# A change to a kernel

A Trainium2 kernel in raw Bass. Each change is traced through the code before it is run; then its result is given, and at the end why.

## The inputs

From the reference program:

~~~python
D_MODEL = 1024
BATCH = 1
SEQ = 256
DEPTH = 2
GRID_W = 64
CTX_LEN = 256
N_MIXERS = 2
EPS = 1e-6
MLA_HEADS = 16
Q_LORA = 512
KV_LORA = 256
QK_NOPE = 64
QK_ROPE = 32
V_HEAD = 64
ROPE_THETA = 10000.0
Q_BLOCK = 128
SSD_EXPAND = 2
SSD_INNER = SSD_EXPAND * D_MODEL
SSD_HEADDIM = 64
SSD_HEADS = SSD_INNER // SSD_HEADDIM
SSD_GROUPS = 4
SSD_STATE = 128
SSD_CONV = 5
SSD_CONV_DIM = SSD_INNER + 2 * SSD_GROUPS * SSD_STATE
SSD_IN_DIM = SSD_INNER + SSD_CONV_DIM + 2 * SSD_HEADS
CHUNK = 128
FFN_HIDDEN = ((8 * D_MODEL // 3 + 255) // 256) * 256
kernel_name = "hybrid_mla_ssd_diffusion_block"
_drawn_inputs = setup_inputs
def setup_inputs(seed: int = 0) -> dict:
    key = jax.random.key(seed)
    ks = jax.random.split(key, 32)
    NA = (DEPTH + 1) // 2
    NB = DEPTH // 2
    f32 = jnp.float32
    nrm = lambda k, shape, s: jax.random.normal(k, shape, f32) * s
    gain = lambda k, shape: 1.0 + 0.02 * jax.random.normal(k, shape, f32)
    dt0 = jnp.exp(jax.random.uniform(ks[22], (NB, 2, SSD_HEADS), f32, math.log(1e-3), math.log(1e-1)))
    return {
        "x": nrm(ks[0], (BATCH, SEQ, D_MODEL), 1.0),
        "c": nrm(ks[1], (BATCH, D_MODEL), 1.0),
        "ctx": nrm(ks[2], (BATCH, CTX_LEN, D_MODEL), 1.0),
        "c_ctx": nrm(ks[3], (D_MODEL,), 1.0),
        "ada_w": nrm(ks[4], (DEPTH, D_MODEL, 6 * D_MODEL), D_MODEL ** -0.5),
        "ada_b": nrm(ks[5], (DEPTH, 6 * D_MODEL), 0.02),
        "norm_mix": gain(ks[6], (DEPTH, D_MODEL)),
        "norm_ffn": gain(ks[7], (DEPTH, D_MODEL)),
        "ffn_w1": nrm(ks[8], (DEPTH, D_MODEL, FFN_HIDDEN), D_MODEL ** -0.5),
        "ffn_w3": nrm(ks[9], (DEPTH, D_MODEL, FFN_HIDDEN), D_MODEL ** -0.5),
        "ffn_w2": nrm(ks[10], (DEPTH, FFN_HIDDEN, D_MODEL), FFN_HIDDEN ** -0.5),
        "mla_w_in": nrm(ks[11], (NA, D_MODEL, Q_LORA + KV_LORA + QK_ROPE), D_MODEL ** -0.5),
        "mla_q_norm": gain(ks[12], (NA, Q_LORA)),
        "mla_w_uq": nrm(ks[13], (NA, Q_LORA, MLA_HEADS * (QK_NOPE + QK_ROPE)), Q_LORA ** -0.5),
        "mla_kv_norm": gain(ks[14], (NA, KV_LORA)),
        "mla_w_ukv": nrm(ks[15], (NA, KV_LORA, MLA_HEADS * (QK_NOPE + V_HEAD)), KV_LORA ** -0.5),
        "mla_w_o": nrm(ks[16], (NA, MLA_HEADS * V_HEAD, D_MODEL), (MLA_HEADS * V_HEAD) ** -0.5),
        "ssd_w_in": nrm(ks[17], (NB, D_MODEL, SSD_IN_DIM), D_MODEL ** -0.5),
        "ssd_conv_w": nrm(ks[18], (NB, SSD_CONV, SSD_CONV_DIM), SSD_CONV ** -0.5),
        "ssd_conv_b": nrm(ks[19], (NB, SSD_CONV_DIM), 0.02),
        "ssd_dt_bias": dt0 + jnp.log(-jnp.expm1(-dt0)),
        "ssd_a_log": jnp.log(jax.random.uniform(ks[20], (NB, 2, SSD_HEADS), f32, 1.0, 16.0)),
        "ssd_d": gain(ks[21], (NB, SSD_HEADS)),
        "ssd_norm": gain(ks[23], (NB, SSD_INNER)),
        "ssd_w_o": nrm(ks[24], (NB, SSD_INNER, D_MODEL), SSD_INNER ** -0.5),
        "final_norm": gain(ks[25], (D_MODEL,)),
    }
def setup_inputs(seed=0):
    import zlib
    import numpy as np
    out = dict(_drawn_inputs(seed))
    spreads = {}
    factors = {'norm_mix': 4.543,
     'norm_ffn': 2.882,
     'mla_q_norm': 8.0,
     'mla_kv_norm': 8.0,
     'ssd_conv_b': 25.156,
     'ssd_d': 64.0,
     'ssd_norm': 36.174,
     'final_norm': 8.308}
    for name, (base, spread) in spreads.items():
        noise = np.random.default_rng([zlib.crc32(name.encode()), seed]).standard_normal(out[name].shape)
        drawn = base * np.exp(spread * noise) if base else spread * noise
        out[name] = __import__('jax').numpy.asarray(drawn.astype(out[name].dtype))
    for name, factor in factors.items():
        out[name] = (out[name] * factor).astype(out[name].dtype)
    return out
~~~

## The kernel

This version passes the check below. Parts that the changes do not touch are left out, as marked.

~~~python
import numpy as np
D = 1024
CTX = 256
LAT = 256
TOK = CTX + LAT
KD = D // 128
HEADS = 16
ROPE = 32
QKD = 96
KQ = 512 // 128
KKV = 256 // 128
HID = 2816
KH = HID // 128
SH = 32
# ... lines 15 to 28 left out
TAB = {"ident": 0, "gt": 128, "lt": 256, "le": 384, "ge": 512, "swap": 640, "cos": 768, "sin": 1024}
NTAB = 1280
IN = 0
VB = IN + 7
HP = VB + 2
WO = HP + 16
F0 = WO + 8
G0 = F0 + 2 * KH
BC = G0 + 3 * KD
# ... lines 38 to 41 left out
F1 = SO + 2 * KD
G1 = F1 + 2 * KH
NBLK = G1 + 3 * KD
# ... lines 45 to 50 left out
RING = 4
CB_BANK = (7, 0)
PT_BANK = (5, 6, 2)
def g0(m):
    return G0 + 3 * m
def block_cols():
    cols = [1024] * NBLK
    for n in range(HP, HP + 16):
        cols[n] = 512
# ... lines 60 to 67 stand in the diff
NORM_K = [8, 2, 4, 8, 8, 16, 8, 8]
SPLIT = {3: (5, 6, 7), 4: (7,)}
NB = [sum(k for v, k in enumerate(NORM_K[:w]) if v not in SPLIT and v != 2) for w in range(len(NORM_K) + 1)]
DONE = [len([v for v in range(w) if v not in SPLIT]) for w in range(len(NORM_K) + 1)]
def pooled(w):
    return NORM_K[w] - len(SPLIT[w]) if w in SPLIT else NORM_K[w] - 1
USED = [len([v for v in range(w) if v not in (0, 5) and v not in SPLIT]) for w in range(len(NORM_K) + 1)]
SQ = [sum(pooled(v) if v in SPLIT else NORM_K[v] for v in range(w) if v not in (0, 5)) for w in range(len(NORM_K) + 1)]
SHARED = (0, 5, 6)
# ... lines 77 to 80 left out
HALF = ((1, 0, CTX), (0, CTX, TOK))
# ... lines 82 to 85 left out
def program(nc, a, out):
# ... lines 87 to 91 left out
    MUL, ADD, SUB = ALU.mult, ALU.add, ALU.subtract
    ds = bass.ds
    with ExitStack() as fixed:
# ... lines 95 to 98 left out
        X = sb("residual", [128, KD, TOK])
        raw = [sb(f"raw{i}", [128, 1024]) for i in range(RING)]
        wh = [sb(f"w_hi{i}", [128, 1024], f32r) for i in range(RING)]
        wl = [sb(f"w_lo{i}", [128, 1024], f32r) for i in range(RING)]
# ... lines 103 to 114 left out
        bank = [fixed.enter_context(nc.psum_tensor(f"bank{i}", [128, 512], f32)) for i in range(8)]
        def tabv(name, n=128):
            return tab[:, TAB[name]:TAB[name] + n]
        with ExitStack() as ph:
            astart = sb("ada_start", [128, ADA0, 1024], f32, ph)
        with ExitStack() as ph:
            Hmh, Hml = (sb(f"mla_h_{p}", [128, KD, TOK], f32r, ph) for p in ("hi", "lo"))
            Oh, Ol = Hmh, Hml
# ... lines 123 to 125 left out
            kf = sb("k_heads", [128, 4, TOK], f32, ph)
            cnh, cnl = (sb(f"c_normed_{p}", [128, KQ + KKV, TOK], f32r, ph) for p in ("hi", "lo"))
            qf = sb("q_heads", [128, 6, TOK], f32, ph)
            qr = sb("q_rope", [128, TOK], f32, ph)
            rope_c, rope_s = (sb(f"rope_{p}", [128, LAT], f32, ph) for p in ("cos", "sin"))
# ... lines 131 to 136 left out
            def halves(O, j, u, r):
                return O[64 * u:64 * u + 64, ds(j, 1), :].rearrange("p o (s h t) -> p (o s) h t", s=2, h=2)[:, :, r, :]
        with ExitStack() as ph:
            H0h, H0l = (sb(f"ffn0_h_{p}", [128, KD, TOK], f32r, ph) for p in ("hi", "lo"))
            U0h, U0l = (sb(f"ffn0_hidden_{p}", [128, KH, TOK], f32r, ph) for p in ("hi", "lo"))
# ... lines 142 to 147 left out
                H1h, H1l = (sb(f"ssd_h_{p}", [128, KD, TOK], f32r, ph2) for p in ("hi", "lo"))
# ... lines 149 to 163 left out
                Hyh, Hyl = (sb(f"y_{p}", [128, KI, LAT], f32r, ph2) for p in ("hi", "lo"))
# ... lines 165 to 173 left out
            H2h, H2l = (sb(f"ffn1_h_{p}", [128, KD, LAT], f32r, ph) for p in ("hi", "lo"))
            U1h, U1l = (sb(f"ffn1_hidden_{p}", [128, KH, LAT], f32r, ph) for p in ("hi", "lo"))
            yout = sb("y_out", [128, KD, LAT], f32, ph)
        raw_loaded = [sem(f"raw_loaded{i}") for i in range(RING)]
        w_hi, w_lo, w_used = sem("w_hi"), sem("w_lo"), sem("w_used")
# ... lines 179 to 191 left out
        q_nope, q_raw, q_ctx, q_perm, rope_part, q_rope = (sem(x) for x in ("q_nope", "q_raw", "q_ctx", "q_swapped", "rope_part", "q_roped"))
        cq_lo, kr_cp, q_rcp = sem("cq_lo"), sem("kr_copied"), sem("q_rcp")
        k_mm, k_out, v_out, v_mm = sem("k_mm"), sem("k_out"), sem("v_out"), sem("v_mm")
        dt_cp, dt_tr = sem("dt_copied"), sem("dt_turned")
        s_mm, maxed, nmax, exp_done, rcp, p_norm = (sem(x) for x in ("scores_mm", "maxed", "negmax", "exp_done", "sum_inv", "p_norm"))
        pt_mm, pt_out, o_mm, o_hi, o_lo = (sem(x) for x in ("pt_mm", "pt_out", "o_mm", "o_hi_", "o_lo_"))
# ... lines 198 to 216 left out
        def _(sp):
            def load(n, s, dst_cols, src):
                if late(n, RING):
                    sp.wait_ge(w_lo, n - RING + 1)
                sp.dma_start(raw[s % RING][:, 0:dst_cols], src).then_inc(raw_loaded[s % RING], 16)
# ... lines 222 to 273 left out
            def both(j, u):
# ... lines 275 to 321 left out
        def _(pool):
# ... lines 323 to 341 left out
            def over_rms_half(w):
                for h, (_, c0, c1) in enumerate(HALF):
                    b = 2 * (w - 3) + h
                    pool.wait_ge(h_inv, b + 1)
                    for k in range(1, KD, 2):
                        if k >= 5:
                            pool.wait_ge(h_lo, 8 * b + k - 3)
                        nc.gpsimd.tensor_tensor(T[:, 6 + k // 2 % 2, c0:c1], X[:, k, c0:c1], T[:, 5, c0:c1], MUL).then_inc(h_nx, 1)
            over_rms(0, lambda k: X[:, k, :], 0, TOK)
            accumulate(2, TOK)
            def scale_probs(i):
                P = P2[i % 2]
                pool.wait_ge(rcp, 3 * i + 1)
                nc.gpsimd.tensor_tensor(P[:, 0, :], P[:, 0, :], rs_[:, 0:1].to_broadcast([128, 512]), MUL).then_inc(p_norm, 1)
                pool.wait_ge(rcp, 3 * i + 2)
                nc.gpsimd.tensor_tensor(P[:, 1, :], P[:, 1, :], rs_[:, 1:2].to_broadcast([128, 512]), MUL).then_inc(p_norm, 1)
                pool.wait_ge(rcp, 3 * i + 3)
                nc.gpsimd.tensor_tensor(P[:, 2, :].rearrange("p (a k) -> p a k", a=2), P[:, 2, :].rearrange("p (a k) -> p a k", a=2),
                                        rs_[:, 2:4].unsqueeze(2).to_broadcast([128, 2, 256]), MUL).then_inc(p_norm, 1)
# ... lines 361 to 368 left out
            pool.wait_ge(w_used, BC)
# ... lines 370 to 374 left out
            def weigh_x(e):
                g, d_ = divmod(e, 2)
                for s, (tt, row) in enumerate(STATE_TILES[d_]):
# ... lines 378 to 380 left out
                    nc.gpsimd.tensor_tensor(
                        xsf[i % 6].rearrange("p (h d) -> p h d", d=64),
                        xtok[:, tt, GW * g:GW * g + GW].rearrange("p (h d) -> p h d", d=64),
                        per_head(w6[:, row, GH * g:GH * g + GH], 64), MUL).then_inc(xs_f, 1)
            def mask_forward(m):
# ... lines 386 to 388 left out
                nc.gpsimd.tensor_tensor(mk[:, 0, :, :], tabv("le").unsqueeze(1).to_broadcast([128, GH, 128]),
                                        per_head(dtA[:, 2 + c, GH * g:GH * g + GH], 128), MUL).then_inc(mk_f, 1)
            def backward(m):
# ... lines 392 to 394 left out
                nc.gpsimd.tensor_tensor(
                    T[:, 4:6, :].rearrange("p a (h q) -> p (a h) q", q=128),
                    cbb[:, 4 * c + g, :].unsqueeze(1).to_broadcast([128, GH, 128]),
                    per_head(dt[:, 2 + c, 32 + GH * g:32 + GH * g + GH], 128), MUL).then_inc(gb, 1)
            def skip(m):
# ... lines 400 to 402 left out
                nc.gpsimd.tensor_tensor(
                    T[:, 7, :].rearrange("p (h d) -> p h d", d=64),
                    xtok[:, 2 + c, GW * g:GW * g + GW].rearrange("p (h d) -> p h d", d=64),
                    per_head(rows[:, 128 + GH * g:128 + GH * g + GH], 64), MUL).then_inc(dx, 1)
# ... lines 407 to 416 left out
            pool.wait_ge(w_used, SO)
# ... lines 418 to 441 left out
        def _(act):
            A = nc.scalar.activation
            def hi(n, s):
                if isinstance(n, int) and n >= NBLK:
                    return
                act.wait_ge(raw_loaded[s % RING], 4 * (n - s % RING) + 16)
                if late(n, RING):
                    act.wait_ge(w_used, n - RING + 1)
                c = COLS[s]
                A(wh[s % RING][:, 0:c], raw[s % RING][:, 0:c], ACT.Copy).then_inc(w_hi, 1)
# ... lines 452 to 476 left out
            def his_half(w, h, ks, hdst, gn, shift):
                m, c0, c1 = HALF[h]
                b = 2 * (w - 3) + h
                for k in ks:
# ... lines 481 to 483 left out
                    else:
# ... lines 485 to 488 left out
                        A(hdst[:, k, c0:c1], v, ACT.Copy).then_inc(h_hi, 1)
# ... lines 490 to 551 left out
            both = [(1, 0, CTX), (0, CTX, TOK)]
# ... lines 553 to 555 left out
            his_shared(0, both, lambda k, c0, c1: Hmh[:, k, c0:c1], lambda k, m: gain[0][:, k, m:m + 1], lambda k, m: mod[0][:, k, m:m + 1])
# ... lines 557 to 559 left out
            for t in range(7):
                act.wait_ge(w_used, IN + t + 1)
                if t == 2:
                    A(kf[64:96, 0, :], bank[0][64:96, :], ACT.Copy).then_inc(proj_out, 1)
                elif t < 2:
                    square(1, t, bank[t % 2][:, :])
                    A(cq[:, t, :], bank[t % 2][:, :], ACT.Copy).then_inc(proj_out, 1)
                else:
                    k = t - 3
                    square(2, k, bank[t % 2][:, :])
                    A(cnh[:, KKV + k, :], bank[t % 2][:, :], ACT.Copy, scale=par[:, PAR["q_norm"] + k:PAR["q_norm"] + k + 1]).then_inc(proj_out, 1)
                hi(IN + t + RING, IN + t + RING)
# ... lines 572 to 575 left out
                if t == 5:
                    for b in range(1, 4):
                        A(kf[64:96, b, :], kf[64:96, 0, :], ACT.Copy).then_inc(kr_cp, 1)
            for g in range(8):
                if g < 7:
                    act.wait_ge(v_mm, g + 1)
                else:
                    act.wait_ge(w_used, VB + 2)
                A(v[:, g // 2, 512 * (g % 2):512 * (g % 2) + 512], bank[2 + g % 4][:, :], ACT.Copy).then_inc(v_out, 1)
                if g == 2:
                    act.wait_ge(ones_set, 4)
                    act.wait_ge(sum_done, DONE[2] + 1)
# ... lines 588 to 606 stand in the diff
                        act.wait_ge(rope_part, 2 * g)
                    A(qr[:, :], banks[0][:, :], ACT.Copy).then_inc(q_raw, 1)
                    act.wait_ge(q_raw, g + 1)
                    if h >= 4:
                        act.wait_ge(s_mm, 3 * (h - 2))
                    for u in range(4):
                        A(qf[64:96, q_slot(h + u), 0:CTX], qr[32 * u:32 * u + 32, 0:CTX], ACT.Copy).then_inc(q_ctx, 1)
                else:
                    h += 2 if kind == "B" else 0
                    act.wait_ge(w_used, HP + b + 1)
                    if h >= 6:
                        act.wait_ge(s_mm, 3 * (h - 4))
                    for u in range(2):
                        A(qf[0:64, q_slot(h + u), :], banks[0][64 * u:64 * u + 64, :], ACT.Copy).then_inc(q_nope, 1)
                if b + 4 < 16 + 4:
                    hi(HP + b + 4, HP + b + 4)
# ... lines 623 to 637 left out
                          bias=nm[:, 2 + t:3 + t], scale=q_scale[:, t:t + 1], accum_out=ssum[:, 2 + t:3 + t]).then_inc(exp_done, 1)
            def pt_split(i, p):
                act.wait_ge(pt_mm, 3 * i + p + 1)
                if i:
                    act.wait_ge(o_mm, i)
                b = bank[PT_BANK[p]]
                if p < 2:
                    dst, src = PT[:, 0:4, 128 * p:128 * p + 128], b[:, :].rearrange("p (k q) -> p k q", q=128)
                else:
# ... lines 647 to 671 stand in the diff
            for m in range(5):
                hi(WO + m + RING, WO + m + RING)
                squares(3, m, 0, 0)
            norm_halves(3, F0 + 1, 5, H0h, lambda k, m: gain[1][:, k, m:m + 1], lambda k, m: mod[0][:, 24 + k, m:m + 1])
            def hidden(j, g, u, nt, U, n, s):
                act.wait_ge(w_used, n + 1)
                if late(g, 2):
                    act.wait_ge(hid_f, g - 1)
                A(T[:, u, 0:nt], bank[2 + 2 * u][:, 0:nt], ACT.Silu).then_inc(silu_done, 1)
                hi(n + 4, s + 4)
                hi(n + 5, s + 5)
                act.wait_ge(hid_f, g + 1)
                A(U[:, ds(j, 1), :].rearrange("p o t -> p (o t)"), T[:, 2 + u, 0:nt], ACT.Copy).then_inc(hid_hi, 1)
# ... lines 685 to 690 left out
            for m in range(7):
                for n in range(g0(m), g0(m + 1)):
                    hi(n + RING, n + RING)
# ... lines 694 to 697 left out
            def conv(t, n, s, u, kind):
                seg = slice(1, 2) if kind == "C" else slice(0, 2)
                o = bank[2 + t if kind == "B" and t >= 2 else u]
                act.wait_ge(w_used, n + 1)
                if late(t, 2):
                    act.wait_ge(conv_tap, 4 * t - 4)
                if kind == "C":
                    A(up[:, u, 1, 2:258], o[:, 256:512], ACT.Copy).then_inc(conv_up, 1)
                else:
                    A(up[:, u, :, 2:258], o[:, :].rearrange("p (s t) -> p s t", s=2), ACT.Copy).then_inc(conv_up, 1)
# ... lines 708 to 722 left out
                if kind == "B":
                    act.wait_ge(conv_y, t + 1)
                    A(BT[:, t, :], T[:, 2 + u, 256:512], ACT.Copy).then_inc(bt_cp, 1)
            for t in range(8):
                conv(t, BC + t, BC + t, t % 2, "BC"[t // 4])
            act.wait_ge(w_used, DT + 1)
            A(dtT[:, :], bank[4][0:64, :], ACT.Copy).then_inc(dt_cp, 1)
# ... lines 730 to 745 left out
            with act.Fori(0, 4) as i:
                for u in range(4):
                    act.wait_ge(w_used, ZS + 4 * i + u + 1)
# ... lines 749 to 758 left out
            def start_state(e):
# ... lines 760 to 762 left out
                A(hst[:, e % 2, 0, :], bank[0][:, :], ACT.Copy).then_inc(st_cp, 1)
# ... lines 764 to 812 left out
        def _(dve):
            V = nc.vector
            def lo(n, s):
                if isinstance(n, int) and n >= NBLK:
                    return
                dve.wait_ge(w_hi, n + 1)
                c = COLS[s]
                V.tensor_tensor(wl[s % RING][:, 0:c], raw[s % RING][:, 0:c], wh[s % RING][:, 0:c].bitcast(f32), SUB).then_inc(w_lo, 1)
# ... lines 821 to 823 left out
            def norm(w, src, nk, groups, gn, hdst, ldst, shift, between=lambda k: None):
# ... lines 825 to 838 left out
                def low(k):
                    dve.wait_ge(nhi, b + k + 1)
                    if shared and k % 2:
                        V.tensor_tensor(ldst(k, t0, t1), T[:, 6 + k // 2 % 2, 0:t1 - t0], hdst(k, t0, t1).bitcast(f32), SUB).then_inc(nlo, 1)
# ... lines 843 to 875 left out
            def matvec(v, r, buf, prod, layer, t):
# ... lines 877 to 879 left out
                for s, (dst, done) in enumerate(((prod[:, :], vec_out), (buf, vec_used))):
                    m = mod[layer][:, ds(t, 1), s:s + 1].rearrange("p t s -> p (t s)")
                    V.scalar_tensor_tensor(dst, buf, 1.0, crow[:, s, :], MUL, MUL, accum_out=m).then_inc(done, 1)
# ... lines 883 to 889 left out
            def gains(which, layer, chunk, name, ready, groups, k):
                dve.wait_ge(ready, groups)
                g = par[:, PAR[name] + 8 * layer:PAR[name] + 8 * layer + 8]
                V.scalar_tensor_tensor(gain[which][:, :, :], mod[layer][:, 8 * chunk:8 * chunk + 8, :], 1.0,
                                       g.unsqueeze(2).to_broadcast([128, 8, 2]), ADD, MUL).then_inc(mod_done, 1)
# ... lines 895 to 907 left out
            both = [(1, 0, CTX), (0, CTX, TOK)]
# ... lines 909 to 913 left out
            for t in range(7):
                if t >= 3:
                    k = t - 3
                    dve.wait_ge(proj_out, t + 1)
                    V.scalar_tensor_tensor(cnl[:, KKV + k, :], bank[t % 2][:, :], par[:, PAR["q_norm"] + k:PAR["q_norm"] + k + 1],
                                           cnh[:, KKV + k, :].bitcast(f32), MUL, SUB).then_inc(cq_lo, 1)
                lo(IN + t + RING, IN + t + RING)
                if t == 2:
                    dve.wait_ge(inputs_in, 32)
                    dve.wait_ge(proj_out, 3)
                    V.tensor_tensor(rtmp[64:96, :], bank[0][96:128, CTX:TOK], tab[96:128, TAB["sin"]:TAB["sin"] + LAT], MUL).then_inc(kr_part, 1)
                    V.tensor_tensor(kf[64:96, 0, CTX:TOK], kf[64:96, 0, CTX:TOK], tab[64:96, TAB["cos"]:TAB["cos"] + LAT], MUL).then_inc(kr_part, 1)
                    dve.wait_ge(kr_part, 2)
                    V.tensor_tensor(kf[64:96, 0, CTX:TOK], kf[64:96, 0, CTX:TOK], rtmp[64:96, :], ADD).then_inc(kr_done, 1)
# ... lines 928 to 935 left out
            for v in range(len(VEC_IN), VEC_HEADS):
                if v == VEC_HEADS - 1:
# ... lines 938 to 940 left out
                    V.tensor_scalar(q_neg[:, :], q_scale[:, :], -1.0, None, MUL).then_inc(q_rcp, 1)
                matvec_mla(v)
            lo(VB + 4, VB + 4)
            lo(VB + 5, VB + 5)
            bias(0, 16, 24, 8)
            def rotate(g, b):
                h = 4 * g
                dve.wait_ge(q_raw, g + 1)
                if g:
# ... lines 950 to 956 stand in the diff
                for u in range(4):
                    r = slice(32 * u, 32 * u + 32)
                    V.tensor_tensor(qf[64:96, q_slot(h + u), CTX:TOK], rope_c[r, :], rope_s[r, :], ADD).then_inc(q_rope, 1)
            def maxes(i, p):
                dve.wait_ge(s_mm, 3 * i + p + 1)
                c = slice(p, p + 1) if p < 2 else slice(2, 4)
                if p < 2:
                    V.tensor_reduce(mx[:, c], bank[p][:, :], AX.X, ALU.max).then_inc(maxed, 1)
                else:
                    V.tensor_reduce(mx[:, c], bank[4][:, :].rearrange("p (a k) -> p a k", a=2), AX.X, ALU.max).then_inc(maxed, 1)
                dve.wait_ge(maxed, 3 * i + p + 1)
                for at in range(c.start, c.stop):
                    tok = (at + 2) % 4
                    V.tensor_tensor(nm[:, at:at + 1], mx[:, at:at + 1], q_neg[:, tok:tok + 1], MUL).then_inc(nmax, 1)
            def inverse(i, p):
                dve.wait_ge(exp_done, 4 * i + (1, 2, 4)[p])
                if late(i, 1):
# ... lines 974 to 1001 stand in the diff
            maxes(0, 1)
            inverse(0, 0)
# ... lines 1004 to 1012 stand in the diff
                for src, c0, c1 in groups:
                    x = X[:, ds(m, 1), c0:c1].rearrange("p o t -> p (o t)")
                    b0 = c0 - groups[0][1]
                    ins = V.scalar_tensor_tensor(x, bank[u][:, b0:b0 + c1 - c0],
                                                 mod[layer][:, ds(8 * chunk + m, 1), src], x, MUL, ADD)
                ins.then_inc(added, 1)
            def add_half(ready, count, m, o, h, layer, chunk):
                dve.wait_ge(ready, count)
                src, c0, c1 = HALF[h]
                V.scalar_tensor_tensor(X[:, m, c0:c1], o[:, 0:256], mod[layer][:, 8 * chunk + m, src:src + 1],
                                       X[:, m, c0:c1], MUL, ADD).then_inc(added, 1)
            def norm_halves(w, n, base, lat_outs, used, gn, hdst, ldst, shift):
# ... lines 1025 to 1031 left out
                def value(h, k):
# ... lines 1033 to 1035 left out
                    V.scalar_tensor_tensor(T[:, 2 + k // 2 % 2, c0:c1], X[:, k, c0:c1], gn(k, m), T[:, 5, c0:c1], MUL, MUL).then_inc(h_nv, 1)
                def low(h, k):
# ... lines 1038 to 1040 left out
                    if k % 2:
                        V.tensor_tensor(ldst[:, k, c0:c1], T[:, 6 + k // 2 % 2, c0:c1], hk, SUB).then_inc(h_lo, 1)
                    else:
                        V.scalar_tensor_tensor(ldst[:, k, c0:c1], T[:, 2 + k // 2 % 2, c0:c1], shift(k, m), hk, ADD, SUB).then_inc(h_lo, 1)
                if len(S) == 3:
                    add_half(w_used, used, 5, lat_outs[0], 1, layer, chunk)
# ... lines 1047 to 1050 left out
                if len(S) == 3:
                    add_half(w_used, used + 1, 6, lat_outs[1], 1, layer, chunk)
                low(0, 0)
                low(0, 1)
                lo(n, n)
# ... lines 1056 to 1058 left out
                lo(n + 1, n + 1)
                add_half(w_used, used + 2, 7, lat_outs[-1], 1, layer, chunk)
# ... lines 1061 to 1063 left out
                lo(n + 2, n + 2)
                low(0, 6)
                low(0, 7)
                dve.wait_ge(added, base + 2 * len(S))
                inverse(1)
                value(1, 0)
                for k in range(0, KD, 2):
                    if k + 2 < KD:
                        value(1, k + 2)
# ... lines 1073 to 1079 stand in the diff
            bias(0, 24, 40, 24)
            gains(1, 0, 4, "norm_ffn", vec_bias, 2, 2)
            for i, m in enumerate(SPLIT[3]):
                add_half(half_out, i + 1, m, bank[1 + i], 0, 0, 2)
            norm_halves(3, F0 + 1, 5, (bank[4], bank[5], bank[0]), WO + 6, lambda k, m: gain[1][:, k, m:m + 1],
                        H0h, H0l, lambda k, m: mod[0][:, 24 + k, m:m + 1])
            def hidden(j, g, u, nt, Uh, Ul, n, s):
                lo(n + 4, s + 4)
                dve.wait_ge(w_used, n + 2)
# ... lines 1089 to 1091 left out
                V.tensor_tensor(T[:, 2 + u, 0:nt], bank[3 + 2 * u][:, 0:nt], T[:, u, 0:nt], MUL).then_inc(hid_f, 1)
                lo(n + 5, s + 5)
                dve.wait_ge(hid_hi, g + 1)
                V.tensor_tensor(Ul[:, ds(j, 1), :].rearrange("p o t -> p (o t)"), T[:, 2 + u, 0:nt],
                                Uh[:, ds(j, 1), :].rearrange("p o t -> p (o t)").bitcast(f32), SUB).then_inc(hid_lo, 1)
# ... lines 1097 to 1124 left out
            def conv(t, n, s, u, kind):
# ... lines 1126 to 1128 left out
                for r in range(1, 5):
                    if r > 1:
                        dve.wait_ge(conv_tap, 4 * t + r - 1)
                    V.scalar_tensor_tensor(acc, up[:, u, seg, r:r + 256], par[:, ds(PAR["conv_w"] + 5 * t + r, 1)],
                                           acc, MUL, ADD).then_inc(conv_tap, 1)
# ... lines 1134 to 1149 left out
            V.scalar_tensor_tensor(V_[:, 1, :], V_[:, 0, :], -1.0, V_[:, 0, :], MUL, ALU.max).then_inc(dt_dve, 1)
# ... lines 1151 to 1166 left out
            V.tensor_tensor(V_[:, 4, :], V_[:, 4, :], V_[:, 5, :], MUL).then_inc(dt_dve, 1)
            dve.wait_ge(dt_dve, 9)
            V.tensor_tensor(V_[:, 4, :], V_[:, 4, :], V_[:, 2, :], MUL).then_inc(dt_dve, 1)
# ... lines 1170 to 1172 left out
            V.scalar_tensor_tensor(dtA[:, :, :], dt[:, :, :], -1.0, rows[:, 64:128].unsqueeze(1).to_broadcast([128, 4, 64]), MUL, MUL).then_inc(dt_dve, 1)
# ... lines 1174 to 1182 left out
            V.tensor_tensor(w6[:, 0:4, :].rearrange("p s h -> p (s h)"), et[:, 0:128], dt[:, 0:2, :].rearrange("p t h -> p (t h)"), MUL).then_inc(w6_done, 1)
            V.tensor_tensor(w6[:, 4, :], et[:, 128:160], dt[:, 2, 0:32], MUL).then_inc(w6_done, 1)
            V.tensor_tensor(w6[:, 5, :], et[:, 160:192], dt[:, 3, 32:64], MUL).then_inc(w6_done, 1)
            dve.wait_ge(cb_mm, 2)
            for c in range(2):
                for dst, name in ((cbf, "le"), (cbb, "ge")):
                    V.tensor_tensor(dst[:, 4 * c:4 * c + 4, :], bank[CB_BANK[c]][:, :].rearrange("p (g q) -> p g q", q=128),
                                    tabv(name).unsqueeze(1).to_broadcast([128, GROUPS, 128]), MUL).then_inc(cb_done, 1)
# ... lines 1191 to 1195 left out
            def states(e):
# ... lines 1197 to 1202 left out
                V.tensor_tensor(heads64(T[:, 6, :]), heads64(bank[0][:, :]), per_head(dtot), MUL).then_inc(st_dec, 1)
# ... lines 1204 to 1207 left out
            def carried(e):
                g, d_ = divmod(e, 2)
                for z in range(2):
# ... lines 1211 to 1214 left out
                    if d_ == 0:
                        if g >= 2:
                            dve.wait_ge(yt_mm, 2 * g - 2)
                        V.tensor_tensor(heads64(y), src, ec, MUL).then_inc(off_rd, 1)
                    else:
# ... lines 1220 to 1222 left out
                        V.tensor_tensor(heads64(T[:, 6, :]), src, ec, MUL).then_inc(off_rd, 1)
# ... lines 1224 to 1235 left out
            def decayed(m):
# ... lines 1237 to 1240 left out
                V.tensor_tensor(W[:, m % 2, :, :], E[:, :, :], T[:, 2:4, :].rearrange("p a (h q) -> p (a h) q", q=128), MUL).then_inc(wf, 1)
# ... lines 1242 to 1247 left out
            def gate(m):
# ... lines 1249 to 1251 left out
                V.tensor_tensor(z, bank[5][:, :].rearrange("p (f q) -> p f q", q=128), z, MUL).then_inc(yt_done, 1)
# ... lines 1253 to 1297 left out
            for k in range(KD):
                V.scalar_tensor_tensor(yout[:, k, :], X[:, k, CTX:TOK], par[:, PAR["final"] + k:PAR["final"] + k + 1],
                                       T[:, 5, 0:LAT], MUL, MUL).then_inc(out_done, 1)
        @block.tensor
        def _(pe):
            mm = nc.tensor.matmul
            def three(o, lh, ll, rh, rl, first, final):
                mm(o, lh, rl, start=first, stop=False)
                mm(o, lh, rh, start=False, stop=False)
                return mm(o, ll, rh, start=False, stop=final)
            def tile(n, s, o, h, l, k0, nk, first, final):
                pe.wait_ge(w_lo, n + 1)
# ... lines 1310 to 1314 left out
            def pair(n, outs, h, l, nk, per, base):
                pe.wait_ge(w_lo, n + 2 * per)
                for k in range(nk):
# ... lines 1318 to 1320 left out
                    for i, o in enumerate(outs):
                        sl = (n + per * i + r) % RING
                        last = three(o, wh[sl][:, w], wl[sl][:, w], h(k), l(k), k == 0, k == nk - 1)
                        if k == nk - 1 and i == 0:
                            last.then_inc(w_used, per)
                last.then_inc(w_used, per)
# ... lines 1327 to 1336 left out
            def turn():
                nc.tensor.transpose(bank[7][:, 256:384], arow[:, :], tabv("ident")).then_inc(row_tr, 1)
# ... lines 1339 to 1347 left out
            def half_pair(w, n, outs, hh_, hl_, h):
                _, c0, c1 = HALF[h]
                pe.wait_ge(w_lo, n + 2)
                for k in range(KD):
                    pe.wait_ge(h_lo, 8 * (2 * (w - 3) + h) + k + 1)
                    ws = slice(128 * k, 128 * k + 128)
                    for i, o in enumerate(outs):
                        sl = (n + i) % RING
                        last = three(o[:, c0:c1], wh[sl][:, ws], wl[sl][:, ws], hh_[:, k, c0:c1], hl_[:, k, c0:c1], k == 0, k == KD - 1)
                        if h and k == KD - 1:
                            last.then_inc(w_used, 1)
# ... lines 1359 to 1366 left out
            def norm_sum(w, n):
                b, K = SQ[w], NORM_K[w]
                pe.wait_ge(root, DONE[w])
                pe.wait_ge(sq_used, b + K - 1 - USED[w])
                mm(bank[NORM_BANK[w]][:, 0:n], ones[:, :], T[:, ACC[w], 0:n], start=True, stop=False)
                pe.wait_ge(sq_ready, b + K)
                mm(bank[NORM_BANK[w]][:, 0:n], ones[:, :], T[:, (b + K - 1) % 2, 0:n], start=False, stop=True).then_inc(sum_done, 1)
# ... lines 1374 to 1395 left out
            for t in range(1, 7):
# ... lines 1397 to 1404 left out
                if t >= 2:
                    tile(IN + t, IN + t, bank[t % 2][:, :], lambda k: Hmh[:, k, :], lambda k: Hml[:, k, :], 0, 8,
                         True, True).then_inc(w_used, 1)
# ... lines 1408 to 1413 left out
            pe.wait_ge(w_lo, VB + 2)
            pe.wait_ge(nlo, NB[2])
            for g in range(8):
                if g >= 4:
                    pe.wait_ge(v_out, g - 3)
                tk, c = slice(128 * (g // 2), 128 * (g // 2) + 128), slice(512 * (g % 2), 512 * (g % 2) + 512)
                for k in range(KKV):
                    sl = (VB + k) % RING
                    last = three(bank[2 + g % 4][:, :], cnh[:, k, tk], cnl[:, k, tk], wh[sl][:, c], wl[sl][:, c], k == 0, k == KKV - 1)
                    if g == 7:
                        last.then_inc(w_used, 1)
                if g < 7:
                    last.then_inc(v_mm, 1)
                if g == 0:
# ... lines 1428 to 1431 left out
                    for t in range(4):
                        tt = slice(128 * t, 128 * t + 128)
                        mm(bank[6][:, t:t + 1], T[:, ACC[2], tt], ones[:, 0:1], start=True, stop=False)
                        last = mm(bank[6][:, t:t + 1], T[:, (b + KQ - 1) % 2, tt], ones[:, 0:1], start=False, stop=True)
                    last.then_inc(sum_done, 1)
            def k_tile(b, half, o):
                sl = (HP + b) % RING
                pe.wait_ge(w_lo, HP + b + 1)
                for k in range(KKV):
                    w = slice(256 * half + 128 * k, 256 * half + 128 * k + 128)
                    last = three(o[:, :], wh[sl][:, w], wl[sl][:, w], cnh[:, k, :], cnl[:, k, :], k == 0, k == KKV - 1)
                last.then_inc(w_used if half else k_mm, 1)
            def q_tile(b, o):
                pe.wait_ge(cq_lo, KQ)
                tile(HP + b, HP + b, o[:, :], lambda k: cnh[:, KKV + k, :], lambda k: cnl[:, KKV + k, :], 0, KQ, True, True).then_inc(w_used, 1)
# ... lines 1447 to 1453 stand in the diff
                    pe.wait_ge(q_ctx, i + 1)
                    pe.wait_ge(q_rope, i + 1)
                    pe.wait_ge(k_out, i + 1)
                if i:
                    pe.wait_ge(exp_done, 4 * i - 3 + p + (p == 2))
                q = q_slot(i)
                if p < 2:
                    qs = slice(CTX + 128 * p, CTX + 128 * p + 128)
                    last = mm(bank[p][:, :], qf[0:QKD, q, qs], kf[0:QKD, i % 4, :], start=True, stop=True)
                else:
                    for t in range(2):
                        qs = slice(128 * t, 128 * t + 128)
                        last = mm(bank[4][:, 256 * t:256 * t + 256], qf[0:QKD, q, qs], kf[0:QKD, i % 4, 0:CTX], start=True, stop=True)
                last.then_inc(s_mm, 1)
            def transpose_probs(i, p):
                P = P2[i % 2]
                pe.wait_ge(p_norm, 3 * i + p + 1)
                if i:
                    pe.wait_ge(pt_out, 3 * i - 2 + p)
                b = bank[PT_BANK[p]]
                if p < 2:
                    for k in range(4):
                        last = nc.tensor.transpose(b[:, 128 * k:128 * k + 128], P[:, p, 128 * k:128 * k + 128], tabv("ident"))
                else:
                    for k in range(2):
                        for t in range(2):
                            last = nc.tensor.transpose(b[:, 256 * k + 128 * t:256 * k + 128 * t + 128],
                                                       P[:, 2, 256 * t + 128 * k:256 * t + 128 * k + 128], tabv("ident"))
                last.then_inc(pt_mm, 1)
            def values(i):
                pe.wait_ge(pt_out, 3 * i + 3)
                if i:
                    pe.wait_ge(o_lo, 2 * i)
                vi = slice(64 * i, 64 * i + 64)
                for k in range(2):
                    for r in range(2):
                        mm(bank[3][64 * r:64 * r + 64, 0:128], v[:, k, vi], PT[:, 4 + k, 128 * r:128 * r + 128], start=k == 0, stop=k == 1)
                for k in range(4):
                    for r in range(2):
# ... lines 1493 to 1524 stand in the diff
            k_tile(0, 1, bank[1])
# ... lines 1526 to 1545 stand in the diff
                _, c0, c1 = HALF[h]
                for m, b in zip(SPLIT[3], banks):
                    if b < 2:
                        pe.wait_ge(added, 5 - b)
                    tile(WO + m, WO + m, bank[b][:, 0:256], lambda k: Oh[:, k, c0:c1], lambda k: Ol[:, k, c0:c1],
                         0, 8, True, True).then_inc(w_used if h else half_out, 1)
                    if h and m == 5:
                        half_sum(3, 0)
            def ffn(j, g, u, nt, h, l, n, s, kwait):
                if kwait is not None:
# ... lines 1556 to 1558 left out
                    pair(n, (bank[2 + 2 * u][:, 0:nt], bank[3 + 2 * u][:, 0:nt]), h, l, KD, 1, kwait)
# ... lines 1560 to 1562 left out
                tile(n, s, bank[2 + 2 * u][:, 0:nt], h, l, 0, 8, True, True).then_inc(w_used, 1)
                if late(g, 2):
                    pe.wait_ge(hid_f, g - 1)
                tile(n + 1, s + 1, bank[3 + 2 * u][:, 0:nt], h, l, 0, 8, True, True).then_inc(w_used, 1)
# ... lines 1567 to 1572 left out
            def w2(q0, m, n, nt, h, l):
                pe.wait_ge(added, q0 + m - 1)
                for r, (k0, nk) in enumerate(((0, 8), (8, 8), (16, KH - 16))):
                    tile(n + r, n + r, bank[m % 2][:, 0:nt], h, l, k0, nk, r == 0, r == 2).then_inc(w_used, 1)
# ... lines 1577 to 1580 left out
            for h in range(2):
                _, c0, c1 = HALF[h]
                for r, (k0, nk) in enumerate(((0, 8), (8, 8), (16, KH - 16))):
                    last = tile(g0(7) + r, g0(7) + r, bank[1 + h][:, 0:256], lambda k: U0h[:, k, c0:c1], lambda k: U0l[:, k, c0:c1],
                                k0, nk, r == 0, r == 2)
                    if h:
                        last.then_inc(w_used, 1)
# ... lines 1588 to 1591 left out
            def conv_tile(t, n, s, u, kind):
# ... lines 1593 to 1595 left out
                tile(n, s, bank[u][:, c], lambda k: H1h[:, k, c], lambda k: H1l[:, k, c], 0, 8, True, True).then_inc(w_used, 1)
# ... lines 1597 to 1607 left out
                conv_tile(t, BC + t, BC + t, t % 2, "C")
                if t < 6:
                    to_tokens(t - 2, t % 2, t - 2)
            pe.wait_ge(w_lo, DT + 1)
# ... lines 1612 to 1614 left out
            last.then_inc(w_used, 1)
# ... lines 1616 to 1630 left out
            F, B = slice(0, SH), slice(SH, 2 * SH)
# ... lines 1632 to 1648 left out
            def z_tile(t, u):
                tile(ZS + t, ZS + u, bank[4 + u % 2][:, 0:LAT], lambda k: H1h[:, k, CTX:TOK],
                     lambda k: H1l[:, k, CTX:TOK], 0, 8, True, True).then_inc(w_used, 1)
# ... lines 1652 to 1670 left out
            def states(e):
# ... lines 1672 to 1674 left out
                for s, (tt, _row) in enumerate(STATE_TILES[d_]):
                    i = 3 * e + s
                    pe.wait_ge(xs_f, i + 1)
                    mm(bank[s // 2][:, :], Bt[:, tt, g, :], xsf[i % 6], start=s != 1, stop=s != 0).then_inc(st_mm, 1)
            def carried(e):
                g, d_ = divmod(e, 2)
                for z in range(2):
# ... lines 1682 to 1686 left out
                    mm(bank[2 + z][:, :], CT[:, g, cs], hst[:, e % 2, z, :], start=True, stop=True).then_inc(off_mm, 1)
# ... lines 1688 to 1735 left out
            for m in range(2, 8):
                pe.wait_ge(added, ADD2 + m - 1)
                for r in range(2):
                    tile(SO + 2 * m + r, SO + 2 * m + r, bank[m % 2][:, 0:LAT], lambda k: Hyh[:, k, :], lambda k: Hyl[:, k, :],
                         8 * r, 8, r == 0, r == 1).then_inc(w_used, 1)
# ... lines 1741 to 1768 left out
        for half, sign in ((0, -1.0), (1, 1.0)):
# ... lines 1770 to 1827 left out
~~~

## The check

Each version is built for the chip and then run in the instruction-level simulator with its race detector on. The run must end, and the outputs must be finite and agree with the reference within bounds. A version can fail by a data race, a semaphore race, a deadlock, NaN or inf, wrong values, a read of memory that it has not written, or a refusal by the build. The simulator fills memory that was never written with NaN and refuses most reads of bytes that still belong to an earlier tile.

## Change 1, to the kernel above

~~~diff
--- before.py
+++ after.py
@@ -60,8 +60,9 @@
     cols[DT] = 512
     return cols
 COLS = block_cols()
-HEAD_BLOCKS = [("K", 0), ("C", 0), ("A", 0), ("B", 0)] + [(kind, g) for g in range(1, 4) for kind in "ABCK"]
-ROPE_STEPS = [b - 4 for b, (kind, g) in enumerate(HEAD_BLOCKS) if kind == "C" and g]
+HEAD_BLOCKS = [("K", 0), ("C", 0), ("A", 0), ("B", 0)] + [(kind, g) for g in range(1, 4) for kind in "ACKB"]
+ROPE_STEPS = [b - 3 for b, (kind, g) in enumerate(HEAD_BLOCKS) if kind == "C" and g]
+WO_PART = {12: (0, 4), 13: (4, 6), 15: (6, 7)}
 VEC_STEPS = [i for i in range(15) if i not in ROPE_STEPS]
 def q_slot(h):
     return h % 6
@@ -588,19 +589,22 @@
                     A(q_root[:, :], bank[6][:, 0:4], ACT.Sqrt, bias=eps_q[:, 0:1], scale=float(QKD) / (128 * KQ)).then_inc(root, 1)
             hi(VB + 4, VB + 4)
             hi(VB + 5, VB + 5)
+            def k_half_out(b, half, o):
+                g = HEAD_BLOCKS[b][1]
+                if half:
+                    act.wait_ge(w_used, HP + b + 1)
+                else:
+                    act.wait_ge(k_mm, g + 1)
+                if g:
+                    act.wait_ge(s_mm, 12 * g - 6 + 6 * half)
+                for u in range(2):
+                    A(kf[0:64, 2 * half + u, :], o[64 * u:64 * u + 64, :], ACT.Copy).then_inc(k_out, 1)
             def project_out(b, banks):
                 kind, g = HEAD_BLOCKS[b]
                 h = 4 * g
                 if kind == "K":
                     for half in range(2):
-                        if half:
-                            act.wait_ge(w_used, HP + b + 1)
-                        else:
-                            act.wait_ge(k_mm, g + 1)
-                        if g:
-                            act.wait_ge(s_mm, 3 * h)
-                        for u in range(2):
-                            A(kf[0:64, 2 * half + u, :], banks[half][64 * u:64 * u + 64, :], ACT.Copy).then_inc(k_out, 1)
+                        k_half_out(b, half, banks[half])
                 elif kind == "C":
                     act.wait_ge(w_used, HP + b + 1)
                     if g:
@@ -647,25 +651,30 @@
                     dst, src = PT[:, 4:6, :], b[:, :].rearrange("p (k q) -> p k q", q=256)
                 A(dst, src, ACT.Copy).then_inc(pt_out, 1)
             def head(i):
+                kind = HEAD_BLOCKS[i + 4][0] if i + 4 < 16 else None
                 for p in (0, 1):
                     if i < 15:
                         exps(i + 1, p)
                     pt_split(i, p)
                 pt_split(i, 2)
+                if kind == "K":
+                    k_half_out(i + 4, 0, bank[7])
                 if i < 15:
                     exps(i + 1, 2)
-                if i + 5 < 16:
-                    project_out(i + 5, (bank[5], bank[6]) if HEAD_BLOCKS[i + 5][0] == "K" else (bank[7],))
+                if kind == "K":
+                    k_half_out(i + 4, 1, bank[7])
+                    hi(HP + i + 8, HP + i + 8)
+                elif kind:
+                    project_out(i + 4, (bank[7],))
                 act.wait_ge(o_mm, i + 1)
                 for r in range(2):
                     A(halves(Oh, i // 2, i % 2, r), bank[3][64 * r:64 * r + 64, 0:256].rearrange("p (s t) -> p s t", s=2), ACT.Copy).then_inc(o_hi, 1)
             project_out(0, (bank[0], bank[1]))
             project_out(1, (bank[7],))
             project_out(2, (bank[5],))
-            project_out(3, (bank[2],))
             for p in range(3):
                 exps(0, p)
-            project_out(4, (bank[7],))
+            project_out(3, (bank[7],))
             for i in range(HEADS):
                 head(i)
             sqrt_table(1)
@@ -950,7 +959,7 @@
                     dve.wait_ge(q_rope, h)
                 V.tensor_tensor(rope_c[:, :], qr[:, CTX:TOK], tabv("cos", LAT), MUL).then_inc(rope_part, 1)
                 dve.wait_ge(q_perm, g + 1)
-                V.tensor_tensor(rope_s[:, :], b[:, 0:LAT], tabv("sin", LAT), MUL).then_inc(rope_part, 1)
+                V.tensor_tensor(rope_s[:, :], b[:, LAT:2 * LAT], tabv("sin", LAT), MUL).then_inc(rope_part, 1)
                 dve.wait_ge(rope_part, 2 * g + 2)
                 if h >= 4:
                     dve.wait_ge(s_mm, 3 * (h - 2))
@@ -974,28 +983,32 @@
                     dve.wait_ge(p_norm, 3 * i - 2 + p)
                 c = slice(p, p + 1) if p < 2 else slice(2, 4)
                 V.reciprocal(rs_[:, c], ssum[:, c]).then_inc(rcp, 1)
+            def out_low(i):
+                for r in range(2):
+                    dve.wait_ge(o_hi, 2 * i + r + 1)
+                    V.tensor_tensor(halves(Ol, i // 2, i % 2, r), bank[3][64 * r:64 * r + 64, 0:256].rearrange("p (s t) -> p s t", s=2),
+                                    halves(Oh, i // 2, i % 2, r).bitcast(f32), SUB).then_inc(o_lo, 1)
             def head(i, v):
                 if i < 15:
                     maxes(i + 1, 0)
                     maxes(i + 1, 1)
+                if i:
+                    out_low(i - 1)
+                if i < 15:
                     inverse(i + 1, 0)
                     maxes(i + 1, 2)
                     inverse(i + 1, 1)
                 if i in ROPE_STEPS:
-                    rotate(HEAD_BLOCKS[i + 4][1], bank[7])
+                    rotate(HEAD_BLOCKS[i + 3][1], bank[3])
                 if v is not None:
                     matvec_mla(v)
                 if i < 15:
                     inverse(i + 1, 2)
-                for r in range(2):
-                    dve.wait_ge(o_hi, 2 * i + r + 1)
-                    V.tensor_tensor(halves(Ol, i // 2, i % 2, r), bank[3][64 * r:64 * r + 64, 0:256].rearrange("p (s t) -> p s t", s=2),
-                                    halves(Oh, i // 2, i % 2, r).bitcast(f32), SUB).then_inc(o_lo, 1)
-                if i + 5 < 16:
-                    lo(HP + i + 9, HP + i + 9)
+                if i + 4 < 16:
+                    lo(HP + i + 8, HP + i + 8)
             lo(HP + 4, HP + 4)
-            rotate(0, bank[7])
-            for b in range(5, 8):
+            rotate(0, bank[3])
+            for b in range(5, 7):
                 lo(HP + b, HP + b)
             dve.wait_ge(q_rcp, 1)
             maxes(0, 0)
@@ -1004,9 +1017,10 @@
             maxes(0, 2)
             inverse(0, 1)
             inverse(0, 2)
-            lo(HP + 8, HP + 8)
+            lo(HP + 7, HP + 7)
             for i in range(HEADS):
                 head(i, VEC_HEADS + VEC_STEPS.index(i) if i in VEC_STEPS else None)
+            out_low(15)
             dve.wait_ge(vec_bias, 1)
             def add(used, m, u, layer, chunk, groups):
                 dve.wait_ge(w_used, used)
@@ -1073,7 +1087,7 @@
                     low(1, k)
                     low(1, k + 1)
             for m in range(5):
-                add(WO + m + 1, m, m % 2, 0, 2, both)
+                add(WO + m + 1, m, m % 2 if m else 7, 0, 2, both)
                 lo(WO + m + RING, WO + m + RING)
                 if m < 4:
                     matvec_mla(VEC_OUT + m)
@@ -1447,7 +1461,9 @@
             def swap(b, o):
                 g = HEAD_BLOCKS[b][1]
                 pe.wait_ge(q_raw, g + 1)
-                mm(o[:, 0:LAT], tabv("swap"), qr[:, CTX:TOK], start=True, stop=True).then_inc(q_perm, 1)
+                if g:
+                    pe.wait_ge(rope_part, 2 * g)
+                mm(o[:, LAT:2 * LAT], tabv("swap"), qr[:, CTX:TOK], start=True, stop=True).then_inc(q_perm, 1)
             def scores(i, p):
                 if p == 0:
                     pe.wait_ge(q_nope, i + 1)
@@ -1493,32 +1509,41 @@
                         last = mm(bank[3][64 * r:64 * r + 64, 128:256], v[:, k, vi], PT[:, k, 128 * r:128 * r + 128], start=k == 0, stop=k == 3)
                 last.then_inc(o_mm, 1)
             def head(i):
-                b = i + 5
+                b = i + 4
                 kind, g = HEAD_BLOCKS[b] if b < 16 else (None, None)
                 if i < 15:
                     for p in range(3):
                         scores(i + 1, p)
                 for p in range(3):
-                    if p < 2 and HEAD_BLOCKS[(b - 1) % 16][0] == "K" and b <= 16:
-                        pe.wait_ge(k_out, 4 * HEAD_BLOCKS[b - 1][1] + 2 * p + 2)
                     transpose_probs(i, p)
                 if i in ROPE_STEPS:
-                    swap(i + 4, bank[7])
+                    swap(i + 3, bank[3])
                 if kind == "A":
-                    pe.wait_ge(rope_part, 2 * g)
+                    pe.wait_ge(q_nope, 4 * g)
                     q_tile(b, bank[7])
-                elif kind == "B":
+                elif kind == "C":
                     pe.wait_ge(q_nope, 4 * g + 2)
                     q_tile(b, bank[7])
-                elif kind == "C":
-                    pe.wait_ge(q_nope, 4 * g + 4)
+                elif kind == "K":
+                    pe.wait_ge(q_raw, g + 1)
+                    k_tile(b, 0, bank[7])
+                elif kind == "B":
+                    pe.wait_ge(k_out, 4 * g + 4)
                     q_tile(b, bank[7])
-                elif kind == "K":
-                    pe.wait_ge(pt_out, 3 * i + 1)
-                    k_tile(b, 0, bank[5])
-                    pe.wait_ge(pt_out, 3 * i + 2)
-                    k_tile(b, 1, bank[6])
+                elif i in WO_PART:
+                    wo_part(*WO_PART[i])
                 values(i)
+                if kind == "K":
+                    pe.wait_ge(k_out, 4 * g + 2)
+                    k_tile(b, 1, bank[7])
+            def wo_part(k0, k1):
+                pe.wait_ge(q_nope, HEADS)
+                pe.wait_ge(w_lo, WO + 1)
+                pe.wait_ge(o_lo, 4 * k1)
+                for k in range(k0, k1):
+                    w = slice(128 * k, 128 * k + 128)
+                    last = three(bank[7][:, :], wh[WO % RING][:, w], wl[WO % RING][:, w], Oh[:, k, :], Ol[:, k, :], k == 0, k == KD - 1)
+                return last
             pe.wait_ge(proj_out, 7)
             pe.wait_ge(cq_lo, KQ)
             k_tile(0, 0, bank[0])
@@ -1526,20 +1551,18 @@
             q_tile(1, bank[7])
             pe.wait_ge(v_out, 8)
             q_tile(2, bank[5])
-            swap(1, bank[7])
-            q_tile(3, bank[2])
+            swap(1, bank[3])
             pe.wait_ge(kr_cp, 3)
             pe.wait_ge(k_out, 4)
             for p in range(3):
                 scores(0, p)
-            pe.wait_ge(rope_part, 2)
-            q_tile(4, bank[7])
-            pe.wait_ge(q_nope, 4)
+            q_tile(3, bank[7])
+            pe.wait_ge(q_nope, 2)
             for i in range(HEADS):
                 head(i)
-            pe.wait_ge(o_lo, 2 * HEADS)
-            for m in range(5):
-                if m >= 2:
+            wo_part(7, KD).then_inc(w_used, 1)
+            for m in range(1, 5):
+                if m >= 3:
                     pe.wait_ge(added, m - 1)
                 tile(WO + m, WO + m, bank[m % 2][:, :], lambda k: Oh[:, k, :], lambda k: Ol[:, k, :], 0, 8, True, True).then_inc(w_used, 1)
             for h, banks in ((0, (1, 2, 3)), (1, (4, 5, 0))):
~~~

### Trace

1. Hunks in order.
- `HEAD_BLOCKS` becomes A, C, K, B per group, `ROPE_STEPS` uses `b - 3`, and `WO_PART` is new.
- ACT: `k_half_out` is split out, with `s_mm` waits `12 * g - 6 + 6 * half`. `head(i)` now serves block `i + 4` through bank 7, and `project_out(3)` comes after `exps(0, p)`.
- DVE: `rotate` reads `b[:, LAT:2 * LAT]`, and its bank becomes 3. `out_low(i - 1)` moves into the next head. The `lo` indices shift. Output column 0 is added from bank 7.
- PE: `swap` writes `o[:, LAT:2 * LAT]` of bank 3 and gains a `rope_part` wait. K halves go through bank 7. `wo_part` accumulates output block 0 in bank 7 during heads 12, 13 and 15. The prologue and the first projection tiles change.

2. Tables. The blocks are 4 A1, 5 C1, 6 K1, 7 B1, 8 A2, 9 C2, 10 K2, 11 B2, 12 A3, 13 C3, 14 K3, 15 B3. `ROPE_STEPS` is 5-3, 9-3, 13-3 = 2, 6, 10. `VEC_STEPS` keeps 12 entries. `swap(i + 3)` at i = 2 names block 5, which is C1, as intended.

3. Weight ring. `project_out(0..3)` issues `hi` for HP+4..HP+7, and head i issues HP+i+8 up to HP+19. DVE does `lo` for HP+4, 5, 6, then HP+7 after `inverse(0, 2)`, then HP+i+8 for i up to 11, which is also HP+19. Could `lo(HP + 7)` block the `exps(0)` that precede its `hi`? It stands after the inverses, so no cycle forms. The counts agree.

4. Bank 7 in the prologue. `q_tile(1, bank[7])` is drained by the `q_raw` copy, and `swap(1)` waits `q_raw >= 1` ahead of `q_tile(3, bank[7])`. Head 0's A1 tile waits `q_nope >= 4`, so B0 has been copied out. Bank 5 is covered by `pe.wait_ge(q_nope, 2)` before the first transpose. Bank 3 for `swap(1)` follows `v_out >= 8`. `scores(0, 0)` waits `q_rope`, so `rotate(0)`'s read of bank 3 precedes `values(0)`. The prologue closes.

5. K halves, g = 1, head 2. The half-0 copy waits `s_mm >= 6` (heads 0 and 1 scored, kf slots 0 and 1). Half 1 waits 12 (heads 2 and 3); `scores(3, ...)` opens head 2, so this is reachable. PE waits `k_out >= 6` before half 1 overwrites bank 7, and B1 waits 8. `scores(4, 0)` needs `k_out >= 5`. For g = 3 the waits are 30 and 36 at head 10, after `scores(11)` reaches 36. These close.

6. q slots. C1 writes slots 4, 5, 0, 1 after `s_mm >= 6`. At head 1 PE has already issued `scores(2)`. A2 writes slots 2 and 3 after `s_mm >= 12`. No live slot is overwritten.

7. `wo_part`. Head 12 takes k 0..3 after `o_lo >= 16` (heads 0 to 7). Head 13 takes 4..5 after 24. Head 15 takes 6 after 28, which `out_low(13)` in DVE's head 14 supplies. The tail takes 7 after 32. Only k = 0 starts the group, and no other printed tile uses bank 7 in between. `q_nope >= 16` covers the last B3 read. This closes.

8. Bank 3 during heads. `values(i)` writes columns 0:256, and `swap` now writes columns 256:512 of the same bank on all partitions. Is `swap` at head 2 ordered after the readers of `values(1)`? Those readers are ACT's `o_hi` copies at the end of ACT `head(1)`, `bank[3][64 * r:64 * r + 64, 0:256]`, and DVE's `out_low(1)`, now in DVE `head(2)`.
The PE queue after `values(1)` runs as follows.
- `scores(3, p)` waits `exp_done` up to 4*3-3+2+1 = 12, which is `exps(2, 2)`. ACT issues that before the `o_hi` of head 1.
- `transpose_probs(2, p)` waits `p_norm` up to 9 and `pt_out` up to 6. `pt_out` 6 is `pt_split(1, 2)`, also before that `o_hi`. `p_norm` 9 comes from Pool after `inverse(2, 2)` in DVE head 1, before `out_low(1)`.
- `swap(5, bank[3])` waits `q_raw >= 2`, set in ACT `head(1)` by `project_out(5)`, ahead of the `o_hi` copies. It also waits `rope_part >= 2`, set by `rotate(0)` long before.
None of these reaches `o_hi` 3 and 4 or `o_lo` 3 and 4. The PE write into bank 3 is therefore unordered with an ACT read and with a DVE read of the same bank and quadrants.

9. Do disjoint columns close it? The Trainium skill's PSUM page says that two engines on one bank and 32-partition quadrant collide even at disjoint columns, without arbitration, and asks for guarding by bank and quadrant. All four quadrants are shared here. So the column split does not close it.

10. The other direction: is DVE's `V.tensor_tensor(rope_s[:, :], b[:, LAT:2 * LAT], ...)` ordered before `values(2)` writes bank 3? `values(2)` waits `pt_out >= 9` and `o_lo >= 4`. `out_low(1)` stands before `rotate` in DVE's head 2, so `o_lo` 4 says nothing of the rope read. `pt_split(2, 2)` follows `exps(3, 1)`, which needs maxima made before `rotate` and nothing made after it. The `k_tile(6, 0, bank[7])` between them waits `q_raw` and weights, not `rope_part`. This second pair is also open. Both recur at heads 6 and 10.

11. Deadlock at head 2. DVE passes `out_low(1)` once ACT's `head(1)` ends, then `rotate(1)` waits `q_perm` 2 from a PE swap that needs only earlier work. ACT's half-0 copy needs `k_mm` 2, which PE gives right after the swap, and PE's half 1 waits `k_out` 6 from that copy. No cycle.

12. Weighing. Slots, ring, counts and the accumulation in bank 7 hold together. The fault met first is at head 2: `swap` writes bank 3 while ACT and DVE may still read the previous head's values there, followed by `values(2)` against the rope read. Both are missing orders on a shared bank and quadrant. Values would stay right at byte level if the columns alone counted, which leaves a small chance of passing. The forecast is a race report for a PSUM bank conflict.

Verdict before the run: it fails with a data race (chance of passing: 14 in 100).

### Result

The version failed with a data race.

~~~text
PsumBankConflict: PSUM bank conflict (core 0): PE WRITE(bank3) and the earlier Activation READ(bank3) both use PSUM bank 3, partitions 0-31, and nothing orders them: the earlier instruction is Activation instruction #120 and engine PE is only synchronized with Activation instructions through #114.
Prior Instruction I-1296 : ACT Activation wait:S[o_mm]>=2 out=[dt.float32r@mla_h_hi_set+262144:[[4096, 64], [256, 2], [1, 128]]] in=[dt.float32@bank3_set:[[512, 64], [1, 256]], 0, 1, 0] func=ActivationFunctionType.Copy  update:S[o_hi_]++1
Current Instruction I-5788 :  PE Matmult wait:S[rope_part]>=2 out=[dt.float32@bank3_set+256:[[512, 128], [1, 256]]] in=[dt.float32@q_rope_set+256:[[512, 128], [1, 256]], dt.float32@tab_set+640:[[1280, 128], [1, 128]]] start_tensor_calc=True stop_tensor_calc=True tile_size=(128, 128) tile_position=(0, 0)  update:S[q_swapped]++1
~~~

## Trying a fix

Steps 8 and 10 found this. `swap` at head 2 writes `bank[3]` columns 256:512 after only `rope_part` 2, while ACT's `o_mm` 2 copy reads the bank. It needs `o_lo` 2 * i; `values(i)` then needs `rope_part` 2 * g + 2. The same waits serve heads 6 and 10.

~~~diff
--- before.py
+++ after.py
@@ -1518,4 +1518,5 @@
                     transpose_probs(i, p)
                 if i in ROPE_STEPS:
+                    pe.wait_ge(o_lo, 2 * i)
                     swap(i + 3, bank[3])
                 if kind == "A":
@@ -1528,4 +1529,5 @@
                     pe.wait_ge(q_raw, g + 1)
                     k_tile(b, 0, bank[7])
+                    pe.wait_ge(rope_part, 2 * g + 2)
                 elif kind == "B":
                     pe.wait_ge(k_out, 4 * g + 4)
~~~

`out_low(i - 1)` waits for both `o_hi` copies, so `o_lo` 2 * i orders both engines' reads before `swap`. The K branch runs at exactly heads 2, 6 and 10, so its `rope_part` wait orders the rope read before `values(i)`. Neither wait closes a cycle: `out_low` precedes `rotate`, which needs only the swap, scores and transposes already issued. The remaining risk is a second conflict in bank 7 or in left-out tail lines that this one hid. Chance of passing: 82 in 100.

The patched version passed the check.

The pass confirms that the two waits leave no fault the check finds; it was not run on a chip. It cures the fault, giving up the overlap of `swap` with `out_low(i - 1)` and of `values(i)` with the rope read. The second wait was not tested alone. "after only `rope_part` 2" is false: `swap` also waits for `q_raw` 2. "needs only the swap, scores and transposes" omits `rotate`'s `q_raw` and `q_rope` waits.

## Why change 1 failed

The deciding rule is in the Trainium skill's PSUM page: a TensorE write and another engine's access that overlap in time in one bank and quadrant collide even at disjoint columns, and the reader mostly gets wrong data. A chip could report `PSUM_COLLISION` and give wrong values here.

Before the change `swap(i + 4, bank[7])` stayed out of the values bank, so the `o_lo` wait in `values(i)` was enough to guard it.

The trace in hindsight. The forecast was right. Step 8 decided it, and its recounted waits (`exp_done` 12, `p_norm` 9, `pt_out` 6, `q_raw` 2) hold. Step 9 rightly refused the column split. The result settles the ACT pair. The DVE read by `out_low(1)` in step 8 and the rope read in step 10 are not named by the message; the patched version orders both, with `o_lo` 4 and `rope_part` 4. The pass agrees with step 11's finding of no cycle, with the added waits in place.

To carry over. When a matmul is moved into columns of a PSUM bank that another product already uses, check that it is ordered after every other engine's access to the same quadrants of that bank, and that the next writer of those quadrants is ordered after the reads of its own result, since disjoint columns give no protection.
